# A change to a kernel

A Trainium2 kernel in raw Bass. Each change is traced through the code before it is run; then its result is given, and at the end why.

## The inputs

From the reference program:

~~~python
D_MODEL = 1024
BATCH = 1
SEQ = 1024
DEPTH = 1
DEC_BATCH = 8
DEC_SEQ = 4
PAST_LEN = 256
PAGE_SIZE = 128
HEAD_DIM = 64
W_FOX = D_MODEL // 4
W_NSA = D_MODEL // 4
W_HG = D_MODEL // 2
H_FOX = W_FOX // HEAD_DIM
H_NSA = W_NSA // HEAD_DIM
DK_HG = 128
DV_HG = 128
H_HG = W_HG // DV_HG
N_NSA_BRANCH_KV = 6
P_IN = 3 * W_FOX + H_FOX + W_NSA + N_NSA_BRANCH_KV * HEAD_DIM + 3 * H_NSA + 2 * H_HG * DK_HG + 2 * W_HG
Q_BLOCK = 128
FOX_FGATE_BIAS = 4.0
CMP_LEN = 32
CMP_STRIDE = 16
CMP_HIDDEN = 128
SLC_LEN = 64
SLC_TOPN = 16
N_LOCAL_FORCED = 2
WINDOW = 512
N_BUCKETS = 32
MAX_DIST = 128
HG_CHUNK = 64
N_EXPERTS = 16
N_GROUPS = 4
E_PER_GROUP = N_EXPERTS // N_GROUPS
TOPK = 2
D_EXPERT = 256
ALPHA = (2 * DEPTH) ** 0.25
BETA = (8 * DEPTH) ** -0.25
EPS = 1e-5
NEG = -1e30
BIG = 1e30
TINY = 1e-30
F32 = jnp.float32
kernel_name = 'hybrid_fox_nsa_hgrn2_grouped_moe_step'
~~~

The reference program's inputs, by name, type and shape:

~~~text
x_prompt: float32 [1, 1024, 1024]
x_sample: float32 [8, 4, 1024]
cache_fox_kv: float32 [1, 20, 128, 2, 4, 64]
cache_fox_logf: float32 [1, 20, 128, 4]
cache_nsa_kv: float32 [1, 20, 128, 4, 64]
state_nsa_win: float32 [1, 8, 256, 2, 64]
state_hgrn: float32 [1, 8, 4, 128, 128]
page_table: int32 [8, 2]
ln_in_g: float32 [1024]
ln_in_b: float32 [1024]
w_in: float32 [1, 1024, 3472]
b_in: float32 [1, 3472]
hg_lb_logits: float32 [1, 512]
hg_norm_g: float32 [1, 128]
nsa_cmp_w1: float32 [1, 2, 32, 64, 128]
nsa_cmp_w2: float32 [1, 2, 128, 64]
nsa_cmp_pe: float32 [1, 2, 32, 64]
rel_bias_table: float32 [32, 4]
w_out: float32 [1, 1024, 1024]
ln1_g: float32 [1, 1024]
ln1_b: float32 [1, 1024]
router_w: float32 [1024, 16]
router_bias: float32 [16]
exp_w1: float32 [1, 16, 1024, 256]
exp_w3: float32 [1, 16, 1024, 256]
exp_w2: float32 [1, 16, 256, 1024]
ln2_g: float32 [1, 1024]
ln2_b: float32 [1, 1024]
~~~

## The kernel

This version passes the check below. Parts that the changes do not touch are left out, as marked.

~~~python
import math
from contextlib import ExitStack
import numpy as np
import concourse.bass as bass
from concourse import mybir
F32 = mybir.dt.float32
I32 = mybir.dt.int32
ALU = mybir.AluOpType
ACT = mybir.ActivationFunctionType
AXX = mybir.AxisListType.X
P = 128
D = 1024
NC = D // P
# ... lines 14 to 53 left out
def shape_constants():
# ... lines 55 to 63 left out
    put("ident", np.eye(P))
# ... lines 65 to 70 left out
    q_of, bk = i // 32, i % 32
# ... lines 72 to 114 left out
CW = sum(w for _, w in CONST.values())
# ... lines 116 to 130 left out
class Engine:
    def __init__(self, ev, e, name):
        self.ev, self.e, self.name, self.jobs = ev, e, name, {}
# ... lines 134 to 145 left out
    def free(self, ring):
        n, depth = self.jobs.get(ring, -1) + 1, len(self.banks[ring])
        return self.at(("drained", ring, n - depth) if n >= depth else "consts_in")
    def emptied(self, ring):
        return self.at(("drained", ring, self.jobs[ring]))
    def bank(self, ring):
        n = self.jobs[ring] = self.jobs.get(ring, -1) + 1
        return self.banks[ring][n % len(self.banks[ring])]
    def filled(self, ring, *events):
        return self.done(("filled", ring, self.jobs[ring]), *events)
    def full(self, ring):
        return self.at(("filled", ring, self.jobs.get(ring, -1) + 1))
    def job(self, ring):
        return self.bank(ring)
    def drained(self, ring, *events):
        return self.done(("drained", ring, self.jobs[ring]), *events)
# ... lines 162 to 165 left out
def program(nc, ctx, I, O_, known):
    ev = Events(nc, ctx, known)
    arena = ctx.enter_context(nc.sbuf_tensor("arena", [P, 53200], F32))
    banks = {r: [ctx.enter_context(nc.psum_tensor(f"{r}{n}", [P, 512], F32))[:, :] for n in range(4)] for r in ("vec", "act")}
    banks["turned"], banks["summed"] = banks["act"][0:3], banks["act"][3:4]
# ... lines 171 to 190 left out
    consts = z.take(CW)
    C = {n: consts[:, a:a + w] for n, (a, w) in CONST.items()}
    ident, ones = C["ident"], C["ones"]
# ... lines 194 to 211 left out
    W = [z.take(4096, NC) for _ in range(2)]
# ... lines 213 to 221 left out
    hk, hb, ke = (z.take(NTOK) for _ in range(3))
    zs = Zone(z.at)
    hs, qe = (z.take(NTOK) for _ in range(2))
# ... lines 225 to 228 left out
    lev = [z.take(NTOK) for _ in range(2)]
# ... lines 230 to 239 left out
    strip_s, strip_w = [z.take(1024) for _ in range(2)], [z.take(640) for _ in range(2)]
# ... lines 241 to 243 left out
    cumf, foxdiag = [z.take(1024) for _ in range(2)], [z.take(SEQ, 8) for _ in range(2)]
    S = [[z.take(1024) for _ in range(2)] for _ in range(2)]
    PT = [z.take(1024, 8) for _ in range(2)]
    Sw = [[zc.take(640), zc.take(64)] for _ in range(2)]
# ... lines 248 to 251 left out
    Wo = Zone(attention_end).take(NC * D, NC)
# ... lines 253 to 262 left out
    Ss = [zs.take(SK) for _ in range(4)]
    PTs = [zs.take(3 * P, 3) for _ in range(4)]
# ... lines 265 to 271 left out
    rs, rb, rm, r1, r2, slot = (zr.take(NT * NE, NT) for _ in range(6))
# ... lines 273 to 283 left out
    hid, hT = [zx.take(FE) for _ in range(2)], [zx.take(2 * P, 2) for _ in range(2)]
    eb = [zx.take(FE) for _ in range(2)]
    xg = [zx.take(D, NC) for _ in range(2)]
    zy = Zone(body + 4 * NTOK + NT * D)
    xgT = [zy.take(D, NC) for _ in range(2)]
    ysb = [zy.take(D, 2) for _ in range(2)]
# ... lines 290 to 299 left out
    PAIRS = [(h, i, kinds) for h in range(H) for i in range(8) for kinds in (("fox", "slc"), ("win", "cmp"))]
# ... lines 301 to 307 left out
    def bias_pieces(h, i, kind, a, n):
        first, L, _ = unit_keys(kind, i)
# ... lines 310 to 323 left out
    xt_bank, ht_bank = (banks["act"][0], banks["vec"][0]), banks["act"][1]
    gu_bank, dn_bank = (banks["vec"][1], banks["vec"][2]), (banks["act"][2], banks["vec"][3])
# ... lines 326 to 345 left out
    def _(e):
        E = Engine(ev, e, "sync")
        xp, xs = I["x_prompt"][0], I["x_sample"].rearrange("b t d -> (b t) d")
        for t in range(NT):
            e.dma_start(X1[:rows(t), t, :], xp[t * P:(t + 1) * P] if t < 8 else xs).then_inc(*E.moved(f"x{t}_in"))
            if t == 2:
                e.dma_start(ln_g, bcast(I["ln_in_g"], D)).then_inc(*E.moved("ln_in"))
                e.dma_start(ln_b, bcast(I["ln_in_b"], D)).then_inc(*E.moved("ln_in"))
                e.dma_start(consts, I["consts"]).then_inc(*E.moved("consts_in"))
# ... lines 355 to 419 left out
        e.dma_start(Wo[0:64, 0:4, :], wo[0:256].rearrange("(h p) n -> p h n", p=HD)).then_inc(*E.moved("wo_in"))
        e.dma_start(Wo[64:128, 0:4, :], wo[256:512].rearrange("(h p) n -> p h n", p=HD)).then_inc(*E.moved("wo_in"))
        e.dma_start(Wo[:, 4:8, :], wo[512:1024].rearrange("(c p) n -> p c n", p=P)).then_inc(*E.moved("wo_in"))
# ... lines 423 to 485 left out
    def _(e):
        E = Engine(ev, e, "tensor")
        E.banks = banks
        mm = e.matmul
# ... lines 490 to 497 left out
        for t in range(NT):
            e.wait_ge(*E.at(("x normal", t)))
            r = rows(t)
            for half in range(2):
# ... lines 502 to 504 left out
                for c in range(4):
                    last = e.transpose(bk[:, c * P:c * P + r], X1[:r, t, (4 * half + c) * P:(4 * half + c + 1) * P], ident[:r, :r])
# ... lines 507 to 545 left out
        for h in range(H):
# ... lines 547 to 568 left out
            for g in range(2):
                e.wait_ge(*E.free("act"))
                bk = E.bank("act")
                for c in range(4):
                    last = e.transpose(bk[:, c * P:(c + 1) * P], ke[:, (4 * g + c) * P:(4 * g + c + 1) * P], ident)
# ... lines 574 to 576 left out
            e.transpose(bk[:NS, 0:P], ke[:, SEQ:], ident).then_inc(*E.filled("act"))
# ... lines 578 to 618 left out
        def turn_keys(t):
# ... lines 620 to 622 left out
            for h in range(H):
                last = e.transpose(bk[0:64, h * P:(h + 1) * P], fkv[:, t, h * HD:(h + 1) * HD], ident)
            last.then_inc(*E.filled("act"))
        def turn_sparse_keys(t):
# ... lines 627 to 629 left out
            for j, a in enumerate((0, 64, 192)):
                last = e.transpose(bk[:, j * P:(j + 1) * P], nkvg[:, t, a:a + P], ident)
# ... lines 632 to 644 left out
        for b in range(0, DB, 2):
            e.wait_ge(*E.free("act"))
            bk = E.bank("act")
            for n in range(4):
                last = e.transpose(bk[:, n * P:(n + 1) * P], KVT[:, b + n // NP, n % NP, :], ident)
# ... lines 650 to 654 left out
        bk = E.bank("vec")
        e.transpose(bk[:, 0:32], pe_sb[0:32, :], ident[0:32, 0:32]).then_inc(*E.filled("vec"))
# ... lines 657 to 666 left out
        last.then_inc(*E.filled("vec", ("filled", "vec", E.jobs["vec"] - 1)))
        e.wait_ge(*E.at("cmp hidden"))
        e.wait_ge(*E.free("vec"))
        bk = E.bank("vec")
        mm(bk[:, 0:NCMP], w2d[:, 0:P], gx[:, 0:NCMP], start=True, stop=True).then_inc(*E.filled("vec"))
        e.wait_ge(*E.free("vec"))
        bk = E.bank("vec")
        mm(bk[:NCMP, 0:64], gx[:, NCMP:2 * NCMP], w2[:, 1, 0:64], start=True, stop=True).then_inc(*E.filled("vec"))
        e.wait_ge(*E.free("vec"))
        bk = E.bank("vec")
        mm(bk[:, 0:120], w2d[:, 0:P], gx[:, 126:246], start=True, stop=True).then_inc(*E.filled("vec"))
        e.wait_ge(*E.free("vec"))
        bk = E.bank("vec")
# ... lines 680 to 700 left out
        def transposes(d):
            h, i, kinds = PAIRS[d]
            e.wait_ge(*E.at(("probs", d)))
            for j, kind in enumerate(kinds):
                _, L, nb = unit_keys(kind, i)
                for a in range(0, nb, 4):
                    e.wait_ge(*E.free("turned"))
                    bk = E.bank("turned")
                    for c in range(min(4, nb - a)):
                        n = min(P, L)
                        last = e.transpose(bk[:n, c * P:(c + 1) * P], score_tiles(d)[j][:, (a + c) * P:(a + c) * P + n], ident)
                    last.then_inc(*E.filled("turned", ("probs turned", d)))
        def values(d):
# ... lines 714 to 724 left out
            else:
                bk = E.banks["summed"][0]
# ... lines 727 to 753 left out
        def project_out(t, half):
# ... lines 755 to 757 left out
            for c in range(NC):
                src = oTh[:, c - 4, t * P:t * P + r] if c >= 4 else QT[:, c, t * P:t * P + r] if t < 8 else oTs[:, c, :]
                last = mm(bk[:r], src, Wo[:, c, half * 512:(half + 1) * 512], start=c == 0, stop=c == NC - 1)
            last.then_inc(*E.filled("vec", "projected out"))
        def turn_sample_keys():
            e.wait_ge(*E.free("vec"))
            bk = E.bank("vec")
            for j, src in enumerate((fkv8[:NS, 0:P], fkv8[:NS, P:2 * P], nkvg8[:NS, 64:192], nkvg8[:NS, 256:384])):
                last = e.transpose(bk[:, j * NS:(j + 1) * NS], src, ident[:NS, :NS])
            last.then_inc(*E.filled("vec"))
            e.wait_ge(*E.at("sparse_cache_in"))
            for b in range(0, DB, 2):
                e.wait_ge(*E.free("act"))
                bk = E.bank("act")
                for n in range(4):
                    last = e.transpose(bk[:, n * P:(n + 1) * P], KK[:, b + n // NP, n % NP, :], ident)
                last.then_inc(*E.filled("act"))
        def turn_fox_keys():
            e.wait_ge(*E.at("fox_cache_in"))
            for b in range(DB):
                e.wait_ge(*E.free("act"))
                bk = E.bank("act")
                for c in range(2):
                    for j in range(NP):
                        last = e.transpose(bk[:, (2 * c + j) * P:(2 * c + j + 1) * P], FoxK[:, b, j, c * P:(c + 1) * P], ident)
# ... lines 783 to 816 left out
                e.wait_ge(*E.free("vec"))
                bk = E.bank("vec")
                for odd in range(2):
                    for b in range(odd, DB, 2):
                        mm(bk[group(b), 0:PAST], QN[s, b, :], KK[s, b].rearrange("p j n -> p (j n)"), start=odd == 0, stop=odd == 1)
                mm(bk[:, PAST:SK], QNall[s, :], KTn[s, slot, :], start=True, stop=True).then_inc(*E.filled("vec"))
            e.wait_ge(*E.free("vec"))
            bk = E.bank("vec")
            for odd in range(2):
                for b in range(odd, DB, 2):
                    last = mm(bk[group(b), 0:NCMPS], QN[64:128, b, :], KCs[64:128, 15 * b:15 * b + 15], start=odd == 0, stop=odd == 1)
            last.then_inc(*E.filled("vec"))
        def turn_sample_probs():
            for k in range(4):
                e.wait_ge(*E.at(("sample probs", k)))
                e.wait_ge(*E.free("act"))
                bk = E.bank("act")
                if k < 3:
                    e.transpose(bk[:, 0:P], Ss[k][:, 0:P], ident)
                    e.transpose(bk[:, P:2 * P], Ss[k][:, P:2 * P], ident)
                    last = e.transpose(bk[:NS, 2 * P:3 * P], Ss[k][:, 2 * P:SK], ident)
                else:
                    last = e.transpose(bk[:NCMPS, 0:P], Ss[k][:, 0:NCMPS], ident)
                last.then_inc(*E.filled("act"))
        def sample_values():
            e.wait_ge(*E.at("sample PT"))
            e.wait_ge(*E.free("vec"))
            bk = E.bank("vec")
            for c in range(2):
                o = slice(c * P, (c + 1) * P)
                mm(bk[:, o], fkv8[:NS, 256 + c * P:256 + (c + 1) * P], PTs[0][:NS, 2, :], start=True, stop=False)
                for b in range(DB):
                    for j in range(NP):
                        last = mm(bk[:, c * P + 16 * b:c * P + 16 * b + 16], FoxV[:, b, j, c * P:(c + 1) * P],
                                  PTs[0][:, j, 16 * b:16 * b + 16], start=False, stop=b * NP + j == 15)
            last.then_inc(*E.filled("vec"))
            e.wait_ge(*E.free("vec"))
            bk = E.bank("vec")
            halves = (slice(0, 64), slice(64, 128))
            for o in halves:
                mm(bk[o, 0:P], nkvg8[:NS, 192:256], PTs[1][:NS, 2, :], start=True, stop=False)
            for o in halves:
                mm(bk[o, 0:P], nkvg8[:NS, 320:384], PTs[2][:NS, 2, :], start=False, stop=False)
            for b in range(0, DB, 2):
                for j in range(NP):
                    for k, v in ((1, slice(64, 128)), (2, slice(0, 64))):
                        for n, o in enumerate(halves):
                            at = slice(16 * (b + n), 16 * (b + n) + 16)
                            mm(bk[o, at], VV[:, b + n, j, v], PTs[k][:, j, at], start=False, stop=False)
                for n, o in enumerate(halves):
                    at = slice(16 * (b + n), 16 * (b + n) + 16)
                    last = mm(bk[o, at], VCs[:NCMPS, b + n, :], PTs[3][:NCMPS, 0, at], start=False, stop=b == DB - 2)
            last.then_inc(*E.filled("vec"))
        def turn_x1(t):
            e.wait_ge(*E.at(("x1", t)))
            r = rows(t)
            for half in range(2):
                ring = "act" if half else "vec"
                e.wait_ge(*E.free(ring))
                bk = E.bank(ring)
                for c in range(4):
                    last = e.transpose(bk[:, c * P:c * P + r], X[:r, t, (4 * half + c) * P:(4 * half + c + 1) * P], ident[:r, :r])
                last.then_inc(*E.filled(ring, ("x1 read", t)))
        def route_logits(g):
            tiles = ROUTED[g]
            a, n = tiles[0] * P, sum(rows(t) for t in tiles)
            e.wait_ge(*E.at(("x1T by act", g)))
            e.wait_ge(*E.at(("x1T by vec", g)))
            e.wait_ge(*E.at("router_in"))
            e.wait_ge(*E.at("router zeros"))
            e.wait_ge(*E.free("act"))
            bk = E.bank("act")
            for c in range(NC):
                o = slice(32 * (c % 4), 32 * (c % 4) + 32)
                last = mm(bk[o, 0:n], rw[:, c, :], x1T[:, c, a:a + n], start=c < 4, stop=c >= 4)
            last.then_inc(*E.filled("act"))
        def sum_logits(g):
            e.wait_ge(*E.at(("logit parts", g)))
            e.wait_ge(*E.free("act"))
            bk = E.bank("act")
# ... lines 897 to 902 stand in the diff
            project_out(t, 0)
            if t == 6:
                route_logits(0)
            if t == 7:
                route_logits(1)
            if t == 8:
                turn_x1(7)
            project_out(t, 1)
            if t == 0:
                turn_sample_keys()
            if t == 1:
                sample_biases()
                turn_fox_keys()
            if t == 2:
                sample_scores()
            if t == 3:
                turn_sample_probs()
            if t == 4:
                sample_values()
            if t == 5:
                for x in ROUTED[0]:
                    turn_x1(x)
            if t == 6:
                sum_logits(0)
                for x in ROUTED[1]:
                    turn_x1(x)
# ... lines 929 to 937 stand in the diff
        n = NT * NE
# ... lines 939 to 944 stand in the diff
            e.wait_ge(*E.at(("rows placed", x // NT)))
# ... lines 946 to 951 stand in the diff
                e.wait_ge(msem["xt_by_act"], k)
                e.wait_ge(msem["xt_by_vec"], k)
            for half in range(2):
                for c in range(4):
                    last = e.transpose(xt_bank[half][:, c * P:(c + 1) * P], xg[b][:, 4 * half + c, :], ident)
                last.then_inc(msem["xt_filled"], 1)
        def turn_hidden(k, b):
            e.wait_ge(msem["hidden_done"], k + 2)
            e.wait_ge(msem["ht_done"], k + 1)
            e.transpose(ht_bank[:, 0:P], hid[b][:, 0:P], ident)
            e.transpose(ht_bank[:, P:2 * P], hid[b][:, P:2 * P], ident).then_inc(msem["ht_filled"], 1)
        def gate_up(k, j, p):
            e.wait_ge(msem["xt_by_act"], k + 1)
            e.wait_ge(msem["xt_by_vec"], k + 1)
            for g in range(2):
                e.wait_ge(msem[f"gu{2 * g + p}_loaded"], 32 * j + 32)
            if after(k, 1):
                e.wait_ge(msem["hidden_done"], k)
            for c in range(NC):
                for g in range(2):
                    o, slot = slice(HR * g, HR * g + HR), (2 * g + p + 1) % 4
                    last = mm(gu_bank[p][o], xgT[p][:, c, o], Wgu[:, slot, c, :], start=c == 0, stop=c == NC - 1)
            last.then_inc(msem["gu_filled"], 1)
        def down(k, j, p):
            e.wait_ge(msem["ht_done"], k + 2)
            for g in range(2):
                e.wait_ge(msem[f"d{2 * g + p}_loaded"], 16 * j + 16)
            for half, done in enumerate(("y_by_act", "y_by_vec")):
                e.wait_ge(msem[done], k + 1)
                for f in range(2):
                    for g in range(2):
                        o, slot = slice(HR * g, HR * g + HR), (2 * g + p + 1) % 4
                        last = mm(dn_bank[half][o], hT[p][:, f, o], Wd[:, slot, f, half * 512:(half + 1) * 512], start=f == 0, stop=f == 1)
                last.then_inc(msem["dn_filled"], 1)
        turn_rows(0, 0)
        turn_rows(1, 1)
        gate_up(0, 0, 0)
        def two_tiles(i):
            turn_rows(2 * i + 2, 0)
            turn_hidden(2 * i, 0)
            gate_up(2 * i + 1, i, 1)
            down(2 * i, i, 0)
            turn_rows(2 * i + 3, 1)
            turn_hidden(2 * i + 1, 1)
            gate_up(2 * i + 2, i + 1, 0)
            down(2 * i + 1, i, 1)
        two_tiles(0)
        with e.Fori(1, SEG - 1) as i:
            two_tiles(i)
        turn_hidden(TILES - 2, 0)
        gate_up(TILES - 1, SEG - 1, 1)
        down(TILES - 2, SEG - 1, 0)
        turn_hidden(TILES - 1, 1)
        down(TILES - 1, SEG - 1, 1)
    @block.scalar
    def _(e):
        E = Engine(ev, e, "scalar")
        E.banks = banks
        act = e.activation
        def rsqrt_of_variance(tag, between=lambda g: None):
            E.stage(tag)
            for g, tiles in enumerate(GROUPS):
                r = rstd[:, tiles[0]:tiles[-1] + 1]
                e.wait_ge(*E.at(("variances", tag, g)))
                act(r, r, ACT.Ln).then_inc(*E.done())
                e.wait_ge(*E.own())
                act(r, r, ACT.Exp, scale=-0.5).then_inc(*E.done(("rstd", tag, g)))
                between(g)
        def transposed(dst, tag, tiles=range(NT)):
            for t in tiles:
                r = rows(t)
                e.wait_ge(*E.full("act"))
                bk = E.job("act")
                e.copy(dst[:, 4:8, t * P:t * P + r], bk.rearrange("p (c n) -> p c n", c=4)[:, :, 0:r]).then_inc(*E.drained("act", tag))
        E.stage("ln0")
        for a in range(0, STRIPW, 512):
            n = min(512, STRIPW - a)
            e.wait_ge(*E.full("act"))
            bk = E.job("act")
            act(strip_tmp[0:H, a:a + n], bk[0:H, 0:n], ACT.Identity, scale=-1.0).then_inc(*E.drained("act", "strip rows"))
# ... lines 1032 to 1134 left out
        for it in range(n + 4):
            d = it - 4
            if d >= 0 and d % 2:
                h, i, _ = PAIRS[d]
# ... lines 1139 to 1142 left out
            if 0 <= d < n:
                h, i, kinds = PAIRS[d]
                for j, kind in enumerate(kinds):
                    _, L, nb = unit_keys(kind, i)
# ... lines 1147 to 1154 left out
            if it < n:
                h, i, kinds = PAIRS[it]
                for j, kind in enumerate(kinds):
                    _, L, _ = unit_keys(kind, i)
# ... lines 1159 to 1272 left out
    def _(e):
        E = Engine(ev, e, "vector")
        E.banks = banks
# ... lines 1276 to 1330 left out
        for h in range(H):
# ... lines 1332 to 1403 left out
            for g in range(2):
                e.wait_ge(*E.full("vec"))
                bk = E.job("vec")
                if g == 0:
                    e.wait_ge(*E.at(("filled", "vec", E.jobs["vec"] + 1)))
# ... lines 1409 to 1460 left out
        bk = E.job("vec")
# ... lines 1462 to 1502 left out
        bk = E.job("vec")
        cp(KC[64:128, 0:NCMP], bk[64:128, 0:NCMP]).then_inc(*E.drained("vec"))
        e.wait_ge(*E.full("vec"))
        bk = E.job("vec")
        cp(VC[:NCMP, :], bk[:NCMP, 0:64]).then_inc(*E.drained("vec"))
        e.wait_ge(*E.full("vec"))
        bk = E.job("vec")
        cp(KCs[64:128, :], bk[64:128, 0:120]).then_inc(*E.drained("vec"))
        e.wait_ge(*E.full("vec"))
        bk = E.job("vec")
# ... lines 1513 to 1550 left out
        def normalise(d):
# ... lines 1552 to 1557 left out
            if d % 2 == 0:
                e.wait_ge(*E.own())
                L = (i + 1) * P
# ... lines 1561 to 1748 left out
        bk = E.job("vec")
# ... lines 1750 to 1784 left out
        bk = E.job("vec")
# ... lines 1786 to 1841 left out
    def _(e):
        E = Engine(ev, e, "gpsimd")
# ... lines 1844 to 1936 left out
def kernel(**inputs):
# ... lines 1938 to 1940 left out
    for n, a in zip(("consts", "level_masks", "bucket_rows", "masked_row"), shape_constants()):
        arrays[n] = a
    known = None
    for _ in range(2):
# ... lines 1945 to 1949 left out
    return tuple(r.results[0][f"out_{n}"] for n, _ in OUTPUTS)
~~~

## The check

Each version is built for the chip and then run in the instruction-level simulator with its race detector on. The run must end, and the outputs must be finite and agree with the reference within bounds. A version can fail by a data race, a semaphore race, a deadlock, NaN or inf, wrong values, a read of memory that it has not written, or a refusal by the build. The simulator fills memory that was never written with NaN and refuses most reads of bytes that still belong to an earlier tile. The race detector takes semaphore waits and drains, with what follows from them, as order. Queue order serves between TensorE's matmuls and transposes, except in the row-tile case below; on another engine it does not order a compute instruction's write after an earlier compute instruction's read, whatever the distance. It also counts as data races, when nothing orders them, two engines on one PSUM bank and 32-partition quadrant, reads included; two matmuls from different row tiles of one tiling mode into one bank and quadrant; and two Pool instructions in which different Q7 cores both read or both write the same 16 partitions, the cores being counted from each operand's start partition. A wait on an engine's compute instruction covers its earlier compute instructions. Most reads of SBUF or PSUM bytes last written under another tensor's name are refused, padding included.

## Change 1, to the kernel above

~~~diff
--- before.py
+++ after.py
@@ -897,6 +897,11 @@
             for n, t in enumerate(ROUTED[g]):
                 last = mm(bk[:rows(t), n * NE:(n + 1) * NE], parts[:, n * P:n * P + rows(t)], C["logit_sum"], start=True, stop=True)
             last.then_inc(*E.filled("act"))
+        def hold_clock(n):
+            e.wait_ge(*E.free("act"))
+            bk = banks["act"][(E.jobs["act"] + 1) % 4]
+            for _ in range(n):
+                mm(bk, ident, consts[:, 0:512], start=True, stop=True)
         for t in range(NT):
             if t == 8:
                 e.wait_ge(*E.at("sample attention done"))
@@ -929,9 +934,11 @@
             if t == 7:
                 sum_logits(1)
                 turn_x1(6)
+        hold_clock(5)
         turn_x1(8)
         route_logits(2)
         sum_logits(2)
+        hold_clock(8)
         e.wait_ge(*E.at("choices"))
         e.wait_ge(*E.free("vec"))
         bk = E.bank("vec")
@@ -939,6 +946,7 @@
         mm(bk[:, 0:n], C["before"], rm.rearrange("p t n -> p (t n)"), start=True, stop=False)
         mm(bk[:, 0:n], ones, csum[:, 0:NT, :].rearrange("p t n -> p (t n)"), start=False, stop=True)
         mm(bk[:, n:n + NE], ones, csum[:, NT, :], start=True, stop=True).then_inc(*E.filled("vec"))
+        hold_clock(9)
         e.wait_ge(*E.free("vec"))
         bk = E.bank("vec")
         for x in range(2 * NT):
@@ -946,6 +954,7 @@
             for g in range(2):
                 last = mm(bk[HR * g:HR * g + HR, 0:TILES], in_row[:, x, :], in_tile[:, x, TILES * g:TILES * (g + 1)], start=x == 0, stop=x == 2 * NT - 1)
         last.then_inc(*E.filled("vec"))
+        hold_clock(9)
         def turn_rows(k, b):
             e.wait_ge(msem[f"x{b}_loaded"], 8 * k - 8 * b + 16)
             if after(k, 1):
~~~

### Trace

1. The hunks, in order.
 - Hunk 1 defines `hold_clock(n)` on the tensor queue: one `E.free("act")` wait, then n matmuls `mm(bk, ident, consts[:, 0:512])` into `banks["act"][(E.jobs["act"] + 1) % 4]`. It has no increment.
 - Hunk 2 calls `hold_clock(5)` before `turn_x1(8)` and `hold_clock(8)` after `sum_logits(2)`.
 - Hunk 3 calls `hold_clock(9)` after the prefix-count job on a vec bank.
 - Hunk 4 calls `hold_clock(9)` after the in_row/in_tile job on a vec bank.

2. Ring accounting. `free` computes n = jobs + 1 and waits for ("drained", "act", n - 4); it changes no count. `bank` would raise the count, but `hold_clock` indexes the list itself. Does the chosen bank match the waited one? Bank (jobs + 1) % 4 was last used by job jobs + 1 - 4, exactly the job whose drain is awaited. With jobs = 10, say, the bank is 3 and the wait is for job 7, also bank 3. The consumers' job numbers stay in step because no job is added.

3. First call, `hold_clock(5)`. The latest act jobs are: t=7 `route_logits(1)` (call it R), `sum_logits(1)` (R+1), `turn_x1(6)` half 1 (R+2), and at t=8 `turn_x1(7)` half 1 (R+3). `project_out` fills "vec". The call waits for drained R. `sum_logits(1)` already waited for ("logit parts", 1), which comes from R's contents. Can this block on something issued later? No, R's drain needs nothing after it. The bank is R's.

4. Next real job. `turn_x1(8)` half 1 is R+4, in the same bank. It repeats the drain wait and then transposes over the held data. Its reader waits for R+4's filled increment. The Trainium skill states that matmuls start and complete in program order, so the five held writes precede that increment. The reader never meets the held values or a held write in flight.

5. `hold_clock(8)`. Jobs are now R+4 (`turn_x1(8)`), R+5 (`route_logits(2)`) and R+6 (`sum_logits(2)`). Next is R+7, in the bank of R+3 (`turn_x1(7)`), and the wait is for drained R+3. `route_logits(2)` waits for ("x1T by act", 2), so that group's copies are needed earlier anyway. Does it destroy the logits from R+6? They lie one bank before, (R+6) % 4 against (R+7) % 4; separate 2 KiB banks, so "choices" can still be read.

6. Both `hold_clock(9)` calls. No act job intervenes, so they write the same bank as step 5. Do they split an accumulation? The first follows `mm(... csum[:, NT, :] ... stop=True).then_inc`, the second follows `last.then_inc`; both groups are complete and in vec banks. `first_mm` clears bits only in its own bank. `last` is not rebound.

7. Aliases. "turned" and "summed" are act[0:3] and act[3]. Could a reader under those rings still be open? They serve the attention pairs; since then many act jobs have passed over all four banks in the same queue, and the drain in step 3 is of R, a later user of that bank. This bank has no older open reader on the printed lines.

8. Expert phase. `xt_bank[0]` is act[0], `ht_bank` act[1], `dn_bank[0]` act[2]. Whichever the held bank is, its last write there is ahead of `turn_rows` in the TensorE queue, and ACT or DVE read after `xt_filled`, `ht_filled` or `dn_filled`. Different row tiles? `ident` spans K = 128, as do the neighbouring transposes of `xg` and `hid`, so no second row tile appears. No unordered engine pair arises.

9. Operands. `bk` is [128, 512] fp32 = 2048 bytes, one bank. The stationary operand is [128, 128] and the moving one [128, 512], both fp32 in SBUF. Is CW at least 512? ident, ones and before are 128 each and `logit_sum` is 16, giving 400; the other constants are in left-out lines, so the last 112 columns rest on these. `consts` is written by one DMA of `I["consts"]`, and `ident` is still used in the expert phase, so the zone's leading part is alive. Whether an omitted line overwrites another column is not printed.

10. Values. Products with the identity are never read, so any large finite mask constant changes no output. The waits are satisfied by drains that precede them, and no semaphore gains an increment, so no wait value shifts.

11. The riskiest new access is the held write into the next act bank while ACT or DVE might still read it. `e.wait_ge(*E.free("act"))`, naming that bank's last job, closes it; TensorE program order covers the later uses. The small remainder is the unseen width and lifetime of `consts`. The forecast is a pass.

Verdict before the run: it passes the check (chance of passing: 91 in 100).

### Result

The version passed the check. It also gave the right result on a Trainium2 chip.

## Why change 1 passed

A near version failed with a data race:

~~~text
RaceCondition: Single-core race (core 0)
WRITE(arena) without proper synchronization with prior op READ(arena) which is PE instruction #3098, but this WRITE is only synchronized with PE instructions through #3089. The current op is SDMA packets on HWDGE queue of SP (qSPDynamicHW) engines 0,1,2,3,4,5,6,7,8,9,10,11,12,13,14,15 (#179 on engine 0).
Prior Instruction I-6001 :  PE Matmult out=[dt.float32@act0_set:[[512, 128], [1, 512]]] in=[dt.float32@arena_set+41338:[[53200, 128], [1, 512]], dt.float32@arena_set:[[53200, 128], [1, 128]]] start_tensor_calc=True stop_tensor_calc=True tile_size=(128, 128) tile_position=(0, 0) 
[cut]
~~~

From that version to this one:

~~~diff
--- before.py
+++ after.py
@@ -902,5 +902,5 @@
             bk = banks["act"][(E.jobs["act"] + 1) % 4]
             for _ in range(n):
-                mm(bk, ident, Wo[:, 0, 0:512], start=True, stop=True)
+                mm(bk, ident, consts[:, 0:512], start=True, stop=True)
         for t in range(NT):
             if t == 8:
~~~

The easiest place to break was not the PSUM bank but the SBUF operand. The matmuls of `hold_clock` carry no `then_inc`, so another queue can know that they are finished only through a later PE increment. That is harmless only if nobody overwrites what they read without waiting for such an increment.

The near version read `Wo[:, 0, 0:512]`. Its message names a PE matmul into `act0` reading 512 columns at arena+41338, then an SP-queue DMA writing the arena while synchronized only through PE #3089, short of #3098. The nine-instruction gap fits a `hold_clock(9)` whose matmuls follow the last increment the DMA knew of; which of the two calls it was is not shown, and the DMA's line is not printed.

`mm(bk, ident, consts[:, 0:512], ...)` moves the read to the constants. The message puts the stationary operand `ident` at arena offset 0. `ident` is still needed by `turn_rows` and `turn_hidden`, so that storage stays live. The full width and lifetime of `consts` rest on left-out lines and the clean run.

The PSUM side holds through `e.wait_ge(*E.free("act"))`, which names the chosen bank's last job, and through TensorE program order. The rule on the read comes from the message and the check's description: a write must be ordered after an earlier read.

The trace in hindsight. The forecast was right. Step 9 decided it, by asking whether the bytes of `consts` stay alive, though it never tied this to the missing increment noted in step 1. The recounts hold: jobs 10 gives bank 3 for both 11 and 7; the first call waits for R, the second for R+3; 3 × 128 + 16 = 400, leaving 112 columns. Step 11 ranked the held bank write as riskiest, while the near run failed on the matmul's SBUF read. Step 9's width and lifetime of `consts`, and step 5's assumption about which tiles group 2 holds, rested on left-out lines. The result settles that no unordered overwrite or unwritten read of `consts[:, 0:512]` occurred in the simulated run.

To carry over. When filler matmuls without an increment are added, check who next overwrites their SBUF operands and whether that writer waits on a later TensorE increment, as well as checking the PSUM bank they write.
